# GpSimd queue: the layer loop's loads of the small per-layer parameters and router constants

A Trainium2 kernel in raw Bass, reviewed for correctness before it was run.

## The reference

~~~python
import jax, jax.numpy as jnp
from jax import lax
import numpy as np
D_MODEL = 1024
BATCH = 1
SEQ = 128
DEPTH = 2
DEC_BATCH = 1
DEC_SEQ = 256
PAST_LEN = 128
GRID_W = 64
N_Q_HEADS = 8
N_KV_HEADS = 2
GQA_GROUP = N_Q_HEADS // N_KV_HEADS
HEAD_DIM = 64
AXIS_DIM = HEAD_DIM // 2
ATTN_WIDTH = N_Q_HEADS * HEAD_DIM
KV_WIDTH = N_KV_HEADS * HEAD_DIM
ROPE_THETA = 10000.0
Q_BLOCK = 128
HGRN_HEADS = 4
HGRN_K = 128
HGRN_V = 128
HGRN_WIDTH = HGRN_HEADS * HGRN_K
HGRN_CHUNK = 64
N_EXPERTS = 16
N_GROUPS = 4
EXPERTS_PER_GROUP = N_EXPERTS // N_GROUPS
TOP_K = 2
D_FF = 512
EPS = 1e-6
IN_WIDTHS = (ATTN_WIDTH, KV_WIDTH, KV_WIDTH, HGRN_WIDTH, HGRN_WIDTH, HGRN_WIDTH, HGRN_WIDTH, HGRN_WIDTH, D_MODEL, D_MODEL)
IN_COLS = ATTN_WIDTH + 2 * KV_WIDTH + 5 * HGRN_WIDTH + 2 * D_MODEL
kernel_name = 'hybrid_gqa_hgrn2_moe_diffusion_step'
F32 = jnp.float32
def split_points():
    pts, acc = [], 0
    for w in IN_WIDTHS[:-1]:
        acc += w
        pts.append(acc)
    return pts
def rms_norm(x, w):
    xf = x.astype(F32)
    y = xf * lax.rsqrt(jnp.mean(xf * xf, axis=-1, keepdims=True) + EPS)
    return (y * w.astype(F32)).astype(x.dtype)
def modulation(silu_cond, w_mod_l, b_mod_l):
    m = silu_cond @ w_mod_l + b_mod_l
    return jnp.split(m[:, None, :], 6, axis=-1)
def modulate(x, w, shift, scale):
    return rms_norm(x, w) * (1 + scale) + shift
def axial_rope_tables(n_tokens):
    rows = n_tokens // GRID_W
    row_ids = jnp.repeat(jnp.arange(rows), GRID_W).astype(F32)
    col_ids = jnp.tile(jnp.arange(GRID_W), rows).astype(F32)
    inv_freq = ROPE_THETA ** (-jnp.arange(0, AXIS_DIM, 2, dtype=F32) / AXIS_DIM)
    ang_r = row_ids[:, None] * inv_freq[None, :]
    ang_c = col_ids[:, None] * inv_freq[None, :]
    ang = jnp.concatenate([ang_r, ang_r, ang_c, ang_c], axis=-1)
    return jnp.cos(ang), jnp.sin(ang)
def apply_axial_rope(x, cos, sin):
    quarter = AXIS_DIM // 2
    def rot_half(u):
        return jnp.concatenate([-u[..., quarter:], u[..., :quarter]], axis=-1)
    rotated = jnp.concatenate([rot_half(x[..., :AXIS_DIM]), rot_half(x[..., AXIS_DIM:])], axis=-1)
    return (x.astype(F32) * cos + rotated.astype(F32) * sin).astype(x.dtype)
def block_attention(q, k, v):
    b, hkv, g, t, hd = q.shape
    nb = t // Q_BLOCK
    qb = q.reshape(b, hkv, g, nb, Q_BLOCK, hd).transpose(3, 0, 1, 2, 4, 5)
    kf, vf = k.astype(F32), v.astype(F32)
    scale = hd ** -0.5
    def one_block(qblk):
        s = jnp.einsum('bhgqd,bhkd->bhgqk', qblk.astype(F32), kf) * scale
        p = jax.nn.softmax(s, axis=-1)
        return jnp.einsum('bhgqk,bhkd->bhgqd', p, vf).astype(q.dtype)
    out = lax.map(one_block, qb)
    return out.transpose(1, 2, 3, 0, 4, 5).reshape(b, hkv * g, t, hd)
def hgrn_chunk_scan(q, k, v, log_f, s0):
    b, h, t, _ = q.shape
    dv = v.shape[-1]
    nc = t // HGRN_CHUNK
    def to_chunks(a):
        return a.reshape(b, h, nc, HGRN_CHUNK, a.shape[-1]).transpose(2, 0, 1, 3, 4).astype(F32)
    incl = jnp.tril(jnp.ones((HGRN_CHUNK, HGRN_CHUNK), dtype=bool))[:, :, None]
    def step(state, blk):
        qc, kc, vc, gc = blk
        bcum = jnp.cumsum(gc, axis=2)
        o_inter = jnp.einsum('bhck,bhkv->bhcv', qc * jnp.exp(bcum), state)
        diff = bcum[:, :, :, None, :] - bcum[:, :, None, :, :]
        decay = jnp.exp(jnp.where(incl, diff, -jnp.inf))
        scores = jnp.einsum('bhtk,bhsk,bhtsk->bhts', qc, kc, decay)
        o_intra = jnp.einsum('bhts,bhsv->bhtv', scores, vc)
        b_last = bcum[:, :, -1:, :]
        k_dec = kc * jnp.exp(b_last - bcum)
        new_state = jnp.exp(b_last[:, :, 0, :])[..., None] * state + jnp.einsum('bhsk,bhsv->bhkv', k_dec, vc)
        return new_state, o_inter + o_intra
    s_final, o = lax.scan(step, s0.astype(F32), (to_chunks(q), to_chunks(k), to_chunks(v), to_chunks(log_f)))
    return o.transpose(1, 2, 0, 3, 4).reshape(b, h, t, dv), s_final
def layer_lower_bounds(lb_logits):
    p = jax.nn.softmax(lb_logits.astype(F32), axis=0)
    return jnp.cumsum(p, axis=0) - p[0:1]
def hgrn_branch(h_q, h_ff, h_fb, h_i, h_g, lb_f, lb_b, hnorm_w, s0_f, s0_b):
    b, t, _ = h_q.shape
    def heads(a, d):
        return a.reshape(b, t, HGRN_HEADS, d).transpose(0, 2, 1, 3)
    q = heads(jax.nn.silu(h_q.astype(F32)), HGRN_K) * (HGRN_K ** -0.5)
    v = heads(h_i.astype(F32), HGRN_V)
    def gates(hf, lb):
        f = lb + (1.0 - lb) * jax.nn.sigmoid(hf.astype(F32))
        return heads(1.0 - f, HGRN_K), heads(jnp.log(f), HGRN_K)
    k_f, lf_f = gates(h_ff, lb_f)
    k_b, lf_b = gates(h_fb, lb_b)
    o_f, s_f = hgrn_chunk_scan(q, k_f, v, lf_f, s0_f)
    def flip(a):
        return jnp.flip(a, axis=2)
    o_b, s_b = hgrn_chunk_scan(flip(q), flip(k_b), flip(v), flip(lf_b), s0_b)
    o = o_f + flip(o_b)
    o = rms_norm(o, hnorm_w) * jax.nn.silu(heads(h_g.astype(F32), HGRN_V))
    o = o.transpose(0, 2, 1, 3).reshape(b, t, HGRN_WIDTH).astype(h_q.dtype)
    return o, s_f, s_b
def token_mixer(h, lw, rope, ctx):
    b, t, _ = h.shape
    a_q, a_k, a_v, h_q, h_ff, h_fb, h_i, h_g, g_attn, g_hgrn = jnp.split(h @ lw['w_in'], split_points(), axis=-1)
    q = rms_norm(a_q.reshape(b, t, N_Q_HEADS, HEAD_DIM), lw['q_norm']).transpose(0, 2, 1, 3)
    k = rms_norm(a_k.reshape(b, t, N_KV_HEADS, HEAD_DIM), lw['k_norm']).transpose(0, 2, 1, 3)
    v = a_v.reshape(b, t, N_KV_HEADS, HEAD_DIM).transpose(0, 2, 1, 3)
    if ctx is None:
        keys, vals = k, v
        s0_f = jnp.zeros((b, HGRN_HEADS, HGRN_K, HGRN_V), F32)
        s0_b = jnp.zeros((b, HGRN_HEADS, HGRN_K, HGRN_V), F32)
    else:
        ctx_k, ctx_v, s0_f, s0_b = ctx
        cos, sin = rope
        q = apply_axial_rope(q, cos, sin)
        k = apply_axial_rope(k, cos, sin)
        keys = jnp.concatenate([k, ctx_k.astype(k.dtype)], axis=2)
        vals = jnp.concatenate([v, ctx_v.astype(v.dtype)], axis=2)
    attn = block_attention(q.reshape(b, N_KV_HEADS, GQA_GROUP, t, HEAD_DIM), keys, vals)
    attn = attn.transpose(0, 2, 1, 3).reshape(b, t, ATTN_WIDTH)
    rec, s_f, s_b = hgrn_branch(h_q, h_ff, h_fb, h_i, h_g, lw['lb_f'], lw['lb_b'], lw['hnorm'], s0_f, s0_b)
    merged = (jax.nn.sigmoid(g_attn) * (attn @ lw['w_br_attn'])
              + jax.nn.sigmoid(g_hgrn) * (rec @ lw['w_br_hgrn']))
    return merged @ lw['w_out'], (k, v, s_f, s_b)
def moe_ffn(h, lw):
    b, t, d = h.shape
    xt = h.reshape(b * t, d)
    scores = jax.nn.sigmoid((xt @ lw['w_router']).astype(F32))
    sel = scores + lw['b_router'].astype(F32)
    grp_score = lax.top_k(sel.reshape(-1, N_GROUPS, EXPERTS_PER_GROUP), TOP_K)[0].sum(-1)
    best = jnp.argmax(grp_score, axis=-1)
    in_group = (jnp.arange(N_EXPERTS) // EXPERTS_PER_GROUP)[None, :] == best[:, None]
    _, idx = lax.top_k(jnp.where(in_group, sel, -jnp.inf), TOP_K)
    w = jnp.take_along_axis(scores, idx, axis=-1)
    w = w / jnp.sum(w, axis=-1, keepdims=True)
    gates = jnp.sum(jax.nn.one_hot(idx, N_EXPERTS, dtype=F32) * w[..., None], axis=1)
    act = jax.nn.silu(jnp.einsum('nd,edf->nef', xt, lw['w_gate'])) * jnp.einsum('nd,edf->nef', xt, lw['w_up'])
    y = jnp.einsum('nef,efd->nd', act * gates[..., None].astype(act.dtype), lw['w_down'])
    return y.reshape(b, t, d)
def run_layer(x, silu_cond, lw, rope, ctx):
    sh1, sc1, g1, sh2, sc2, g2 = modulation(silu_cond, lw['w_mod'], lw['b_mod'])
    out, ctx_tensors = token_mixer(modulate(x, lw['norm1'], sh1, sc1), lw, rope, ctx)
    x = x + g1 * out
    x = x + g2 * moe_ffn(modulate(x, lw['norm2'], sh2, sc2), lw)
    return x, ctx_tensors
def setup_inputs(seed: int = 0) -> dict:
    key = jax.random.key(seed)
    ks = jax.random.split(key, 32)
    def nrm(k, shape, scale=1.0):
        return jax.random.normal(k, shape, F32) * scale
    return {
        'x_prompt': nrm(ks[0], (BATCH, SEQ, D_MODEL)),
        'x_sample': nrm(ks[1], (DEC_BATCH, DEC_SEQ, D_MODEL)),
        'cache_k': nrm(ks[2], (DEC_BATCH, DEPTH, N_KV_HEADS, PAST_LEN, HEAD_DIM)),
        'cache_v': nrm(ks[3], (DEC_BATCH, DEPTH, N_KV_HEADS, PAST_LEN, HEAD_DIM)),
        'state_fwd': nrm(ks[4], (DEC_BATCH, DEPTH, HGRN_HEADS, HGRN_K, HGRN_V), 0.5),
        'state_bwd': nrm(ks[5], (DEC_BATCH, DEPTH, HGRN_HEADS, HGRN_K, HGRN_V), 0.5),
        'c': nrm(ks[6], (DEC_BATCH, D_MODEL)),
        'c_ctx': nrm(ks[7], (D_MODEL,)),
        'norm1_w': 1.0 + nrm(ks[8], (DEPTH, D_MODEL), 0.02),
        'norm2_w': 1.0 + nrm(ks[9], (DEPTH, D_MODEL), 0.02),
        'w_mod': nrm(ks[10], (DEPTH, D_MODEL, 6 * D_MODEL), 0.5 * D_MODEL ** -0.5),
        'b_mod': nrm(ks[11], (DEPTH, 6 * D_MODEL), 0.02),
        'w_in': nrm(ks[12], (DEPTH, D_MODEL, IN_COLS), D_MODEL ** -0.5),
        'q_norm_w': 1.0 + nrm(ks[13], (DEPTH, HEAD_DIM), 0.02),
        'k_norm_w': 1.0 + nrm(ks[14], (DEPTH, HEAD_DIM), 0.02),
        'hgrn_lb_fwd': 1.0 + nrm(ks[15], (DEPTH, HGRN_WIDTH), 0.1),
        'hgrn_lb_bwd': 1.0 + nrm(ks[16], (DEPTH, HGRN_WIDTH), 0.1),
        'hgrn_norm_w': 1.0 + nrm(ks[17], (DEPTH, HGRN_V), 0.02),
        'w_br_attn': nrm(ks[18], (DEPTH, ATTN_WIDTH, D_MODEL), ATTN_WIDTH ** -0.5),
        'w_br_hgrn': nrm(ks[19], (DEPTH, HGRN_WIDTH, D_MODEL), HGRN_WIDTH ** -0.5),
        'w_out': nrm(ks[20], (DEPTH, D_MODEL, D_MODEL), D_MODEL ** -0.5),
        'w_router': nrm(ks[21], (D_MODEL, N_EXPERTS), D_MODEL ** -0.5),
        'b_router': nrm(ks[22], (N_EXPERTS,), 0.01),
        'w_exp_gate': nrm(ks[23], (DEPTH, N_EXPERTS, D_MODEL, D_FF), D_MODEL ** -0.5),
        'w_exp_up': nrm(ks[24], (DEPTH, N_EXPERTS, D_MODEL, D_FF), D_MODEL ** -0.5),
        'w_exp_down': nrm(ks[25], (DEPTH, N_EXPERTS, D_FF, D_MODEL), D_FF ** -0.5),
    }
def reference(x_prompt, x_sample, cache_k, cache_v, state_fwd, state_bwd, c, c_ctx,
              norm1_w, norm2_w, w_mod, b_mod, w_in, q_norm_w, k_norm_w, hgrn_lb_fwd, hgrn_lb_bwd,
              hgrn_norm_w, w_br_attn, w_br_hgrn, w_out, w_router, b_router,
              w_exp_gate, w_exp_up, w_exp_down):
    lb_f_all = layer_lower_bounds(hgrn_lb_fwd)
    lb_b_all = layer_lower_bounds(hgrn_lb_bwd)
    def layer_weights(l):
        return {'norm1': norm1_w[l], 'norm2': norm2_w[l], 'w_mod': w_mod[l], 'b_mod': b_mod[l],
                'w_in': w_in[l], 'q_norm': q_norm_w[l], 'k_norm': k_norm_w[l],
                'lb_f': lb_f_all[l], 'lb_b': lb_b_all[l], 'hnorm': hgrn_norm_w[l],
                'w_br_attn': w_br_attn[l], 'w_br_hgrn': w_br_hgrn[l], 'w_out': w_out[l],
                'w_router': w_router, 'b_router': b_router,
                'w_gate': w_exp_gate[l], 'w_up': w_exp_up[l], 'w_down': w_exp_down[l]}
    silu_ctx = jax.nn.silu(c_ctx)[None, :]
    xp = x_prompt
    ks_out, vs_out, sf_out, sb_out = [], [], [], []
    for l in range(DEPTH):
        xp, (kc, vc, sf, sb) = run_layer(xp, silu_ctx, layer_weights(l), None, None)
        ks_out.append(kc)
        vs_out.append(vc)
        sf_out.append(sf)
        sb_out.append(sb)
    new_cache_k = jnp.stack(ks_out, axis=1)
    new_cache_v = jnp.stack(vs_out, axis=1)
    new_state_fwd = jnp.stack(sf_out, axis=1)
    new_state_bwd = jnp.stack(sb_out, axis=1)
    rope = axial_rope_tables(x_sample.shape[1])
    silu_c = jax.nn.silu(c)
    xs = x_sample
    for l in range(DEPTH):
        ctx = (cache_k[:, l], cache_v[:, l], state_fwd[:, l], state_bwd[:, l])
        xs, _ = run_layer(xs, silu_c, layer_weights(l), rope, ctx)
    return (xp, xs, new_cache_k, new_cache_v, new_state_fwd, new_state_bwd)
_drawn_inputs = setup_inputs
def setup_inputs(seed=0):
    import zlib
    import numpy as np
    out = dict(_drawn_inputs(seed))
    spreads = {}
    factors = {'cache_k': 3.142,
     'state_fwd': 8.0,
     'state_bwd': 8.0,
     'norm1_w': 2.798,
     'q_norm_w': 8.0,
     'k_norm_w': 2.86,
     'hgrn_norm_w': 4.239}
    for name, (base, spread) in spreads.items():
        noise = np.random.default_rng([zlib.crc32(name.encode()), seed]).standard_normal(out[name].shape)
        drawn = base * np.exp(spread * noise) if base else spread * noise
        out[name] = __import__('jax').numpy.asarray(drawn.astype(out[name].dtype))
    for name, factor in factors.items():
        out[name] = (out[name] * factor).astype(out[name].dtype)
    return out
~~~

## The kernel before

This version deadlocked:

~~~text
DeadlockException: Deadlock detected!
simulate(): machine quiescent with 34 timeline(s) still parked — deadlock:
  core 0 I-1217: parked on SemWait { wait: SyncWait { sync_type: semaphore, id: 143, ant_name: Some("qk_T"), wait_mode: sem_ge_imm, wait_value: Some(5), wait_reg: None }, receive_overhead_ns: 8 }
  core 0 I-1218: parked on DeviceAcquire { device: Engine { engine: Activation, component: WAIT_STAGE }, role: OTHER, parts: DeviceParts { mask: 65535, mode: 0 } }
  core 0 I-1220: parked on DeviceAcquire { device: Engine { engine: Activation, component: WAIT_STAGE }, role: OTHER, parts: DeviceParts { mask: 65535, mode: 0 } }
  core 0 I-2961: parked on SemWait { wait: SyncWait { sync_type: semaphore, id: 143, ant_name: Some("qk_T"), wait_mode: sem_ge_imm, wait_value: Some(1), wait_reg: None }, receive_overhead_ns: 7 }
  core 0 I-2963: parked on DeviceAcquire { device: Engine { engine: DVE, component: WAIT_STAGE }, role: OTHER, parts: DeviceParts { mask: 65535, mode: 0 } }
  core 0 I-2965: parked on DeviceAcquire { device: Engine { engine: DVE, component: WAIT_STAGE }, role: OTHER, parts: DeviceParts { mask: 65535, mode: 0 } }
  core 0 I-2967: parked on DeviceAcquire { device: Engine { engine: DVE, component: WAIT_STAGE }, role: OTHER, parts: DeviceParts { mask: 65535, mode: 0 } }
  core 0 I-5251: parked on DeviceAcquire { device: Engine { engine: PE, component: WAIT_STAGE }, role: OTHER, parts: DeviceParts { mask: 65535, mode: 0 } }
[cut]
~~~

Parts that the change does not touch are left out, as marked.

~~~python
from contextlib import ExitStack
import numpy as np
import concourse.bass as bass
from concourse import mybir
F32 = mybir.dt.float32
I32 = mybir.dt.int32
U8 = mybir.dt.uint8
ALU = mybir.AluOpType
ACT = mybir.ActivationFunctionType
AX = mybir.AxisListType
P = 128
D = 1024
KC = D // P
NT = 3
TOK = NT * P
DEPTH = 2
NQ, NKV, HD = 8, 2, 64
HH, HK = 4, 128
SEG = HH * NT
NE, NG, EPG = 16, 4, 4
FF = 512
BLK = 64
EPS = 1e-6
GRID_W = 64
ROPE_THETA = 10000.0
MAX_EXTRA = 12
YROWS = (NE + MAX_EXTRA) * BLK
XROWS = YROWS + BLK
FAR = 10000.0
NLOAD = NE - 2
MODS = 12
MOD_FIRST = 4
MOD_BEHIND = {"hq": 4, "fb": 6}
MOD_LEV = 8
COL_MODS = [0, 1, 2, 3, 12, 13, 14, 15]
ROW_MODS = [m for m in range(DEPTH * MODS) if m not in COL_MODS]
# ... lines 37 to 45 left out
MIX_UNITS = [mix_units(L) for L in range(DEPTH)]
MIX_SLOTS = 4
NU = [len(u) for u in MIX_UNITS]
UNIT_NO = [{u: n for n, u in enumerate(units)} for units in MIX_UNITS]
LAST_GROUP = {"q": NT - 1, "kv": NT - 1, "hq": HH - 1, "ff": HH - 1, "fb": HH - 1, "i": NT - 1, "g": NT - 1,
# ... lines 51 to 75 left out
GROUPS = [groups(L) for L in range(DEPTH)]
ALL_GROUPS = [(L, g) for L in range(DEPTH) for g in GROUPS[L]]
GROUP_NO = {lg: n for n, lg in enumerate(ALL_GROUPS)}
# ... lines 79 to 85 left out
UNIT_SLOT = [unit_slots(L)[0] for L in range(DEPTH)]
SLOT_LOADS = [[UNIT_SLOT[L].count(s) for s in range(9)] for L in range(DEPTH)]
EXPERT_LOADS = [8] * 3 + [7] * 3 + [1] * 3
FIRST_EXPERTS = [sorted(range(MIX_SLOTS), key=lambda s: unit_slots(L)[1][s]) + [4, 5] for L in range(DEPTH)]
def held_before(L, n):
    return max(i for i in range(n) if UNIT_SLOT[L][i] == UNIT_SLOT[L][n])
ATT_STEPS = 4 * NT
ATT_AT = {g: k for k, g in enumerate([("hq", 3)] + [("ff", h) for h in range(HH)] + [("fb", h) for h in range(HH)]
                                     + [("i", t) for t in range(NT)] + [("g", 0), ("g", 1)])}
NLEV = 7
LEV_STEPS = NLEV + 1
LEV_TILES = LEV_STEPS * NT
O_BANK = (6, 7, 2)
SMALL_LOADS = 16 * 9
# ... lines 100 to 103 left out
NCONST = 784
def shape_constants():
# ... lines 106 to 120 left out
    sign = np.tile(np.repeat([-1.0, 1.0], 16), 2).astype(np.float32)
# ... lines 122 to 131 left out
def build(nc, a, o):
    y_prompt, y_sample, new_k, new_v, new_sf, new_sb = o
    mod_scr = nc.dram_tensor("mod_scr", [DEPTH, 2, 6 * D], F32, kind="Internal").ap()
    y_scr = nc.dram_tensor("y_scr", [YROWS, D], F32, kind="Internal").ap()
    x_scr = nc.dram_tensor("x_scr", [XROWS, D], F32, kind="Internal").ap()
    with ExitStack() as ctx:
        def sb(name, shape, dt=F32):
            return ctx.enter_context(nc.sbuf_tensor(name, shape, dt))
        def sem(name):
            return ctx.enter_context(nc.semaphore(name))
# ... lines 142 to 176 left out
        S = ring[:, 4:6, :].rearrange("p a b -> p (a b)")
        Q = S[:, 0:1536].rearrange("p (t c) -> p t c", t=NT)
# ... lines 179 to 184 left out
        PT = S[:, 7168:7936].rearrange("p (u k) -> p u k", u=2)
        AT = S[:, 1536:3072].rearrange("p (s t) -> p s t", s=SEG)
        E = [S[:, 3072:4608], S[:, 4608:6144]]
        orow = E[1].rearrange("p (t c) -> p t c", t=NT)
        MB = modb[:, 0:2].rearrange("p a b c -> p (a b c)")
        attnT = MB[:, 0:1536].rearrange("p (r t) -> p r t", r=4)
        W = [S[:, 6144:7680], MB[:, 1536:3072]]
        LR = (E, W)
# ... lines 193 to 234 left out
        pG = [ctx.enter_context(nc.psum_tensor(f"pG{i}", [P, 512], F32)) for i in range(2)]
        pS = ctx.enter_context(nc.psum_tensor("pS", [P, 2, 512], F32))
        pX = [ctx.enter_context(nc.psum_tensor(f"pX{i}", [P, 512], F32)) for i in range(4)]
# ... lines 238 to 243 left out
        lb_ready = sem("lb_ready")
        small_in = sem("small_in")
        x_in = sem("x_in")
        zeroed = sem("zeroed")
# ... lines 248 to 324 left out
        e_P = sem("e_P")
        e_gather = sem("e_gather")
        e_xT01 = sem("e_xT01")
        x_zero = sem("x_zero")
        x_put = sem("x_put")
        x_got = [sem("x_got0"), sem("x_got1")]
        xo_first = sem("xo_first")
        xo_got = sem("xo_got")
        e_xTp = sem("e_xTp")
        e_xT = sem("e_xT")
        e_gate = sem("e_gate")
        e_up = sem("e_up")
        e_silu = sem("e_silu")
        e_act = sem("e_act")
        e_aTp = sem("e_aTp")
        e_aT = sem("e_aT")
        e_down = sem("e_down")
        e_y = sem("e_y")
        e_ydma = [sem("e_ydma0"), sem("e_ydma1")]
        v_pe = sem("v_pe")
        v_dve = sem("v_dve")
        v_act = sem("v_act")
        v_dma = sem("v_dma")
        y_all = sem("y_all")
        yg_in = [sem(f"yg_in{t}") for t in range(NT)]
        x_done = sem("x_done")
        dve_own = sem("dve_own")
        pool_own = sem("pool_own")
        out_done = sem("out_done")
        block = ctx.enter_context(nc.Block())
        def loads_before(L, s):
            return sum(SLOT_LOADS[l][s] + EXPERT_LOADS[s] for l in range(L))
        def landed_n(L, name):
            n = UNIT_NO[L][name]
            s = UNIT_SLOT[L][n]
            return s, 16 * (loads_before(L, s) + UNIT_SLOT[L][:n].count(s) + 1)
        def landed_e(L, s, p):
            return 16 * (loads_before(L, s) + SLOT_LOADS[L][s]) + (p + 1) * 16
        def gno(L, name):
            return GROUP_NO[L, name]
        EVAC = {
            "mod": lambda L, i: (mod_evac, i + 1),
            "ms": lambda L, i: (ms_evac, ROW_MODS.index(i) + 1),
            "mc": lambda L, i: (mc_evac, COL_MODS.index(i) + 1),
            "q": lambda L, i: (qkv_evac, 2 * NT * L + i + 1),
            "kv": lambda L, i: (qkv_evac, 2 * NT * L + NT + i + 1),
            "hq": lambda L, i: (hgq_ready, HH * L + i + 1),
            "ff": lambda L, i: (f_sig, 2 * HH * L + i + 1),
            "fb": lambda L, i: (f_sig, 2 * HH * L + HH + i + 1),
            "i": lambda L, i: (vrow_ready, NT * L + i + 1),
            "g": lambda L, i: (sg_mul, NT * L + i + 1),
            "ga": lambda L, i: (ga_ready, KC * L + i + 1),
            "wba": lambda L, i: (wba_done, KC * L + i + 1),
            "gh": lambda L, i: (gh_ready, KC * L + i + 1),
            "wbh": lambda L, i: (wbh_done, KC * L + i + 1),
            "wo": lambda L, i: (wo_evac, 2 * NT * L + i + 1),
        }
        def mod_parts(m):
            return modb[:, 2, 0, 512 * (m % 2):512 * (m % 2 + 1)]
        def mods_stored(m, parity):
            return 32 * len([i for i in ROW_MODS if i < m and i % 2 == parity])
        def bc(ap, shape, axis):
            return ap.unsqueeze(axis).broadcast_to(shape)
        @block.sync
        def _(sp):
            sp.dma_start(prow[0:8, :], a["c_ctx"].rearrange("(k c) -> k c", k=8)).then_inc(setup_in, 16)
            sp.dma_start(prow[8:16, :], a["c"].rearrange("b (k c) -> (b k) c", k=8)).then_inc(setup_in, 16)
            for d, n in enumerate(("hgrn_lb_fwd", "hgrn_lb_bwd")):
                sp.dma_start(prow[16 + 8 * d:24 + 8 * d, :],
                             a[n].rearrange("l (h c) -> (l h) c", h=HH)).then_inc(setup_in, 16)
            sp.dma_start(prow[32:48, :], a["norm1_w"].rearrange("l (k c) -> (l k) c", k=KC)).then_inc(setup_in, 16)
            sp.dma_start(const[:, :], a["consts"]).then_inc(setup_in, 16)
            ov = sp.alloc_register("sp_further")
            sp.reg_mov(ov, 0)
            def unit(L, name):
                s = UNIT_SLOT[L][UNIT_NO[L][name]]
                kind, i = name
                dst = ring[:, s, :].rearrange("p (k n) -> p k n", k=KC)
                if kind == "mod":
                    c0 = 512 * (i % MODS)
                    src = a["w_mod"][i // MODS].rearrange("(k p) n -> p k n", p=P)[:, :, c0:c0 + 512]
                elif kind == "wba" or kind == "wbh":
                    dst = ring[:, s, :].rearrange("p (k n) -> p k n", k=4)
                    src = a["w_br_attn" if kind == "wba" else "w_br_hgrn"][L].rearrange("(k p) n -> p k n", p=P)
                elif kind == "wo":
                    src = a["w_out"][L].rearrange("(k p) n -> p k n", p=P)[:, :, 512 * i:512 * (i + 1)]
                else:
                    width = 256 if kind == "kv" else 512
                    c0 = COL0[name]
                    dst = dst[:, :, 0:width]
                    src = a["w_in"][L].rearrange("(k p) n -> p k n", p=P)[:, :, c0:c0 + width]
                sp.dma_start(dst, src).then_inc(landed[s], 16)
            def expert(L, e, s0, part):
                if part < 2:
                    src = a[("w_exp_gate", "w_exp_up")[part]][L, e, :, :].rearrange("(p k) n -> p (k n)", p=P)
                    dst = weights[s0 + part]
                else:
                    src = a["w_exp_down"][L, e, :, :].rearrange("(a p c) n -> p a (c n)", a=2, p=P)
                    dst = weights[s0 + part].rearrange("p (a m) -> p a m", a=2)
                return sp.dma_start(dst, src).then_inc(landed[s0 + part], 16)
            def count_further(e):
                sp.reg_add(ov, ov, sp.value_load(nov[0:1, bass.ds(e, 1)], min_val=0, max_val=5))
            def further_done(e, gate_and_up=False):
                count_further(e)
                sp.wait_ge(v_pe, sp.snap(ov) * 4 + (V0 - 2 if gate_and_up else V0))
            for L in range(DEPTH):
                for n, name in enumerate(MIX_UNITS[L]):
                    if n >= MIX_SLOTS:
                        sp.wait_ge(group, gno(L, last_group(MIX_UNITS[L][held_before(L, n)])) + 1)
                    elif L > 0:
                        if n == 0:
                            sp.wait_ge(e_down, L * NE - 1)
                            further_done(NE - 2)
                        if n == 2:
                            sp.wait_ge(yg_in[NT - 1], 32 * L)
                        if n == 1:
                            sp.wait_ge(e_down, L * NE)
                            further_done(NE - 1)
                    unit(L, name)
                    if (L, name) == (0, ("ff", 0)):
                        sp.wait_ge(zeroed, 1)
                        for i, r in enumerate(range(NE * BLK, YROWS, P)):
                            sp.dma_start(y_scr[r:r + P, :].rearrange("p (a c) -> p a c", a=4),
                                         bc(zeros, [P, 4, 256], 1)).then_inc((*e_ydma, v_dma)[i % 3], 16)
                    if (L, name) == (0, ("wo", 1)):
                        for r in range(0, XROWS - BLK, P):
                            sp.dma_start(x_scr[r:r + P, :].rearrange("p (a c) -> p a c", a=4),
                                         bc(zeros, [P, 4, 256], 1)).then_inc(x_zero, 16)
                        sp.dma_start(x_scr[XROWS - BLK:XROWS, :].rearrange("p (a c) -> p a c", a=4),
                                     bc(zeros[0:BLK, :], [BLK, 4, 256], 1)).then_inc(x_zero, 16)
                for slot in FIRST_EXPERTS[L]:
                    if slot < MIX_SLOTS:
                        last = max(n for n in range(NU[L]) if UNIT_SLOT[L][n] == slot)
                        sp.wait_ge(group, gno(L, last_group(MIX_UNITS[L][last])) + 1)
                    elif slot == MIX_SLOTS:
                        sp.wait_ge(x_mid, 2 * NT * (L + 1))
                        if L == 0:
                            for s in (*e_ydma, v_dma):
                                sp.wait_ge(s, Y0)
                            sp.wait_ge(x_zero, X0)
                    expert(L, slot // 3, 3 * (slot // 3), slot % 3)
                sp.wait_ge(h_ready, NT * (2 * L + 2))
                expert(L, 2, 6, 0)
                sp.wait_ge(rt_log, L + 1)
                expert(L, 2, 6, 1)
                sp.wait_ge(route_ready, L + 1)
                sp.wait_ge(e_gather, 2 * (L + 1))
                sp.wait_ge(x_put, 16 * 2 * NT * (L + 1))
                expert(L, 2, 6, 2)
                def behind(p, c0, c):
                    n, e, s0 = p * 2 + c0, p * 2 + c, 3 * ((c + 1) % 2)
                    sp.wait_ge(e_gate, p * 2 + (L * NE + c0 + 1))
                    further_done(n, gate_and_up=True)
                    expert(L, e, s0, 0)
                    sp.wait_ge(e_up, p * 2 + (L * NE + c0 + 1))
                    expert(L, e, s0, 1)
                    sp.wait_ge(e_down, p * 2 + (L * NE + c0 + 1))
                    sp.wait_ge(v_pe, sp.snap(ov) * 4 + V0)
                    expert(L, e, s0, 2)
                behind(0, 0, 3)
                behind(0, 1, 4)
                count_further(2)
                with sp.Fori(1, 6) as p:
                    behind(p, 1, 3)
                    behind(p, 2, 4)
                behind(6, 1, 3)
            sp.wait_ge(x_done, NT * (DEPTH - 1) + 1)
            sp.dma_start(y_prompt[0], xs[:, 0, :]).then_inc(out_done, 16)
            for t in range(1, NT):
                sp.wait_ge(x_done, NT * (DEPTH - 1) + t + 1)
                sp.dma_start(y_sample[0, (t - 1) * P:t * P, :], xs[:, t, :]).then_inc(out_done, 16)
            sp.wait_ge(out_done, 16 * NT)
            sp.wait_ge(st_stored, 16 * 2 * DEPTH)
            sp.wait_ge(kv_stored, 16 * 2 * DEPTH)
        @block.gpsimd
        def _(pool):
            own = [0]
            def link(ins):
                own[0] += 1
                ins.then_inc(pool_own, 1)
                pool.wait_ge(pool_own, own[0])
            def load_norm(L):
                pool.dma_start(nw[:, :], a["norm2_w"][L:L + 1, :].broadcast_to([P, D])).then_inc(nw_in, 16)
            def load_mod(L, v, dst, s):
                for cnd in range(2):
                    src = mod_scr[L, cnd:cnd + 1, v * D:(v + 1) * D]
                    pool.dma_start(modb[:, dst, cnd, :], src.broadcast_to([P, D])).then_inc(s, 16)
            def mean_root(s, n, stat0, width, done):
                pool.wait_ge(s, n)
                return pool.tensor_tensor(stat[:, stat0:stat0 + width], stat[:, stat0:stat0 + width],
                                          half[:, 0:width], ALU.pow).then_inc(done, 1)
            pool.wait_ge(zeroed, 1)
            for L in range(DEPTH):
                pool.dma_start(brow[0:6 * D // P, L, :], a["b_mod"][L].rearrange("(r c) -> r c", c=P)).then_inc(layer_in, 16)
            for L in range(DEPTH):
                for t in range(NT):
                    mean_root(ms_done, 2 * NT * L + t + 1, t, 1, rstd_done)
                if L == 0:
                    pool.wait_ge(landed[3], 16)
                for n, (dst, name, w) in enumerate(((qnw, "q_norm_w", HD), (knw, "k_norm_w", HD), (hnw, "hgrn_norm_w", HK))):
                    for L in range(DEPTH):
                        pool.dma_start(dst[:, L, :], a[name][L:L + 1, :].broadcast_to([P, w])).then_inc(small_in, 16)
                pool.dma_start(wr[:, :, :], a["w_router"].rearrange("(p k) e -> p k e", p=P)).then_inc(small_in, 16)
                pool.dma_start(br[:, :], a["b_router"].rearrange("(a e) -> a e", a=1).broadcast_to([P, NE])).then_inc(small_in, 16)
                pool.dma_start(masks[:, :, :].rearrange("p s t -> p (s t)"), a["masks"]).then_inc(small_in, 16)
                pool.wait_ge(h_ready, 2 * NT * L + NT)
                ck = a["cache_k"][0, L].rearrange("g k d -> k g d")
                for u in range(2):
                    pool.dma_start(Kd[:, 3, :, u, :], ck).then_inc(ctx_in, 16)
                pool.dma_start(Vt[:, 3, :].rearrange("p (g d) -> p g d", g=NKV),
                               a["cache_v"][0, L].rearrange("g k d -> k g d")).then_inc(ctx_in, 16)
                for d, n in enumerate(("state_fwd", "state_bwd")):
                    pool.dma_start(St[:, d, :, :], a[n][0, L].rearrange("h k v -> k h v")).then_inc(ctx_in, 16)
                load_norm(L)
                for n in range(2 * NT):
                    isq, t = n < NT, n % NT
                    heads = NQ if isq else NKV
                    r0 = 16 + 8 * n
                    mean_root(qk_ms, 2 * NT * L + n + 1, r0, heads, pool_own)
                    own[0] += 1
                    pool.wait_ge(pool_own, own[0])
                    x = Q[:, t, :].rearrange("p (h d) -> p h d", h=NQ) if isq else Kd[:, t, :, 0, :]
                    w = (qnw if isq else knw)[:, L, :]
                    link(pool.tensor_tensor(x, x, bc(stat[:, r0:r0 + heads], [P, heads, HD], 2), ALU.mult))
                    last = pool.tensor_tensor(x, x, bc(w, [P, heads, HD], 1), ALU.mult)
                    if t > 0:
                        link(last)
                        cos = const[:, C_COS + HD * (t - 1):C_COS + HD * t]
                        sin = const[:, C_SIN + HD * (t - 1):C_SIN + HD * t].rearrange("p (a b c) -> p a b c", a=2, b=2)
                        A = scratch[:, 0:HD * heads].rearrange("p (h d) -> p h d", h=heads)
                        B = scratch[:, 512:512 + HD * heads].rearrange("p (h d) -> p h d", h=heads)
                        x5 = x.rearrange("p h (a b c) -> p h a b c", a=2, b=2)
                        B5 = B.rearrange("p h (a b c) -> p h a b c", a=2, b=2)
                        pool.tensor_tensor(A, x, bc(cos, [P, heads, HD], 1), ALU.mult)
                        for b in range(2):
                            last = pool.tensor_tensor(B5[:, :, :, b, :], x5[:, :, :, 1 - b, :],
                                                      bc(sin[:, :, b, :], [P, heads, 2, 16], 1), ALU.mult)
                        link(last)
                        last = pool.tensor_tensor(x, A, B, ALU.add)
                    if not isq:
                        link(last)
                        last = pool.tensor_scalar(Kd[:, t, :, 1, :], x, 1.0, None, ALU.mult)
                    last.then_inc(qk_ready, 1)
                pool.wait_ge(at_outv, ATT_STEPS * (L + 1))
                pool.wait_ge(C_ready, 2 * (L + 1))
                for s in range(1, LEV_STEPS):
                    m = 64 >> (s - 1)
                    if s >= 2:
                        pool.wait_ge(lv_mm, LEV_TILES * L + NT * (s - 1))
                    base, mid = [], []
                    for d in range(2):
                        base.append(Cs[d][:, :, 1 - d:129 - d].rearrange("p s (b u m) -> p s b u m", u=2, m=m))
                        mids = Cs[d][:, :, m:m + 128 - 2 * m + 1:2 * m] if m < 64 else Cs[d][:, :, 64:65]
                        mid.append(mids.unsqueeze(3).broadcast_to([P, SEG, 64 // m, m]))
                    left, right = (x.rearrange("p (s b u m) -> p s b u m", s=SEG, u=2, m=m) for x in LR[s % 2])
                    pool.tensor_tensor(left[:, :, :, 0, :], mid[0], base[0][:, :, :, 0, :], ALU.subtract)
                    pool.tensor_tensor(left[:, :, :, 1, :], base[1][:, :, :, 1, :], mid[1], ALU.subtract).then_inc(lv_D, 1)
                    pool.tensor_tensor(right[:, :, :, 0, :], mid[1], base[1][:, :, :, 0, :], ALU.subtract)
                    pool.tensor_tensor(right[:, :, :, 1, :], base[0][:, :, :, 1, :], mid[0], ALU.subtract).then_inc(lv_D, 1)
                for d, dst in ((0, E[0]), (1, W[0])):
                    pool.wait_ge(lv_mm, LEV_TILES * L + NT * (LEV_STEPS - 1 + d))
                    end = Cs[d][:, :, 128:129].broadcast_to([P, SEG, P])
                    pool.tensor_tensor(dst.rearrange("p (s t) -> p s t", s=SEG), end, Cs[d][:, :, 1 - d:129 - d],
                                       ALU.subtract).then_inc(fin_D, 1)
                for t in range(NT):
                    pool.wait_ge(sg_mul, NT * L + t + 1)
                    s4 = sg[:, t, :].rearrange("p (h v) -> p h v", h=HH)
                    pool.tensor_tensor(s4, s4, bc(hnw[:, L, :], [P, HH, HK], 1), ALU.mult).then_inc(sg_ready, 1)
                for t in range(NT):
                    mean_root(o_ms, NT * L + t + 1, 64 + 4 * t, HH, o_rstd)
                for b in range(2):
                    pool.wait_ge(mod_stored[b], mods_stored(MOD_LEV * (L + 2), b))
                load_mod(L, 2, 2, gate_in)
                pool.wait_ge(group, gno(L, ("wba", KC - 1)) + 1)
                pool.wait_ge(o_mm, NT * (L + 1))
                pool.wait_ge(st_ready, 4 * (L + 1))
                load_mod(L, 3, 0, mods_in)
                load_mod(L, 4, 1, mods_in)
                for t in range(NT):
                    mean_root(ms_done, NT * (2 * L + 1) + t + 1, t, 1, rstd_done)
                pool.wait_ge(x_mid, 2 * NT * (L + 1))
                load_mod(L, 5, 2, gate_in)
                pool.wait_ge(x_zero, X0)
                pool.wait_ge(route_ready, L + 1)
                for t in range(NT):
                    for c in range(2):
                        pool.indirect_dma_start(x_scr[:, :], bass.IndirectOffsetOnAxis(ap=idx[:, c, t:t + 1], axis=0),
                                                hrow[:, t, :], None).then_inc(x_put, 16)
                pool.wait_ge(x_put, 16 * 2 * NT * (L + 1))
                def load_rows(row, dst, s):
                    for hf in range(2):
                        pool.dma_start(dst[BLK * hf:BLK * (hf + 1), :],
                                       x_scr[bass.ds(row, BLK), 512 * hf:512 * (hf + 1)]).then_inc(s, 16)
                for j in range(2):
                    load_rows((2 + j) * BLK, xrow[j], x_got[j])
                load_rows(NE * BLK, xrow_o, xo_first)
                with pool.Fori(1, NLOAD // 2) as p:
                    for j in range(2):
                        pool.wait_ge(e_xTp, p * 2 + (NLOAD * L + j - 1))
                        load_rows(p * (2 * BLK) + (2 + j) * BLK, xrow[j], x_got[j])
                pool.wait_ge(y_all, L + 1)
                for t in range(NT):
                    for c in range(2):
                        pool.indirect_dma_start(results[:, t, c, :], None, y_scr[:, :],
                                                bass.IndirectOffsetOnAxis(ap=idx[:, c, t:t + 1], axis=0)
                                                ).then_inc(yg_in[t], 16)
        @block.scalar
        def _(act):
            def sync_group(L, name):
                act.wait_ge(group, gno(L, name) + 1)
                return bank[gno(L, name) % 2]
            act.sem_inc(e_silu, 1)
            act.sem_inc(e_y, 1)
            act.sem_inc(xo_got, 1)
            act.wait_ge(setup_in, 16 * 6)
            act.activation(prow[0:16, :], prow[0:16, :], ACT.Silu).then_inc(prow_silu, 1)
            act.wait_ge(lb_ready, 1)
            act.activation(lbe[:, 1:3, :], lbe[:, 1:3, :], ACT.Exp).then_inc(lb_ready, 1)
            act.wait_ge(landed[0], 16)
            act.dma_start(xs[:, 0, :], a["x_prompt"][0]).then_inc(x_in, 16)
            act.dma_start(xs[:, 1:3, :], a["x_sample"][0].rearrange("(t p) c -> p t c", p=P)).then_inc(x_in, 16)
            further = act.alloc_register("act_further")
            further_l = act.alloc_register("act_further_layer")
            act.reg_mov(further, 0)
            def mod_copy(L, m):
                ps = sync_group(L, ("mod", m))
                if m - 2 in COL_MODS:
                    act.wait_ge(group, gno(0, ("mc", m - 2)) + 1)
                elif m >= 2:
                    act.wait_ge(mod_stored[m % 2], mods_stored(m, m % 2))
                act.copy(mod_parts(m), ps).then_inc(mod_evac, 1)
            def mod_store(L, m):
                ps = sync_group(L, ("ms", m))
                r = 32 * (m % 2)
                act.copy(mod_parts(m)[r:r + 32, :], ps[r:r + 32, :]).then_inc(ms_evac, 1)
                act.wait_ge(ms_evac, ROW_MODS.index(m) + 1)
                for cnd in range(2):
                    dst = mod_scr[m // MODS, cnd:cnd + 1, 512 * (m % MODS):512 * (m % MODS + 1)]
                    act.dma_start(dst, mod_parts(m)[r + 16 * cnd:r + 16 * cnd + 1, :]).then_inc(mod_stored[m % 2], 16)
            def mods_behind(L, kind):
                if L == 0 and kind in MOD_BEHIND:
                    m = MOD_BEHIND[kind]
                    mod_copy(L, m)
                    mod_copy(L, m + 1)
                    mod_store(L, m)
                    mod_store(L, m + 1)
            def hT_half(n, t):
                act.wait_ge(hT_made, 2 * NT * n + 2 * t + 2)
                act.copy(hT[:, 4:8, t * P:(t + 1) * P],
                         bank[3 + 2 * t].rearrange("p (k t) -> p k t", k=4)).then_inc(hT_a, 1)
            def scale_y(L, t):
                act.wait_ge(yg_in[t], 32 * (L + 1))
                y0 = results[:, t, 0, :]
                act.activation(y0, y0, ACT.Identity, scale=wgt[:, 0, t:t + 1]).then_inc(y_scaled, 1)
            def norm1_square(L, t):
                if L == 0:
                    act.wait_ge(x_in, 32)
                else:
                    act.wait_ge(x_done, NT * (L - 1) + t + 1)
                act.activation(gen[:, D * (2 * NT + t):D * (2 * NT + t + 1)], xs[:, t, :], ACT.Square,
                               accum_out=stat[:, t:t + 1]).then_inc(sq_done, 1)
            def norm1_out(L, t):
                cnd = min(t, 1)
                act.wait_ge(hT_made, 2 * NT * 2 * L + 2 * t + 2)
                act.wait_ge(mc_evac, MOD_FIRST * (L + 1))
                for k in range(4, KC):
                    ins = act.activation(hT[:, k, t * P:(t + 1) * P], bank[3 + 2 * t][:, P * (k - 4):P * (k - 3)],
                                         ACT.Identity, bias=modT[:, L, 0, k, cnd:cnd + 1],
                                         scale=modT[:, L, 1, k, cnd:cnd + 1])
                ins.then_inc(hT_a, 1)
            def norm2(L):
                for t in range(NT):
                    act.wait_ge(x_mid, 2 * NT * L + 2 * t + 2)
                    act.activation(hrow[:, t, :], xs[:, t, :], ACT.Square,
                                   accum_out=stat[:, t:t + 1]).then_inc(sq_done, 1)
                    if t > 0:
                        hT_half(2 * L + 1, t - 1)
                hT_half(2 * L + 1, NT - 1)
            def att(L, k):
                if k < ATT_STEPS:
                    nk = P if k % NT == 0 else 3 * P
                    c0 = 80 + 8 * (k % 2)
                    act.wait_ge(at_max, ATT_STEPS * L + k + 1)
                    if k >= 2:
                        act.wait_ge(at_PT, ATT_STEPS * L + k - 1)
                    for u in range(2):
                        act.activation(prob[:, k % 2, u, 0:nk], bank[2 + u][:, 0:nk], ACT.Exp,
                                       bias=stat[:, c0 + 2 + u:c0 + 3 + u], scale=float(HD) ** -0.5,
                                       accum_out=stat[:, c0 + 4 + u:c0 + 5 + u]).then_inc(at_exp, 1)
                if 1 <= k <= ATT_STEPS:
                    nk = P if (k - 1) % NT == 0 else 3 * P
                    act.wait_ge(at_PT, ATT_STEPS * L + k)
                    if k >= 2:
                        act.wait_ge(at_out, ATT_STEPS * L + k - 1)
                    act.copy(PT[:, 1, 0:nk], bank[5][:, 0:nk]).then_inc(at_PTa, 1)
            def lev(L, s):
                if s < LEV_STEPS:
                    for side in range(2):
                        act.wait_ge(lv_D, 2 * (NLEV * L + s - 1) + side + 1)
                        x = LR[s % 2][side]
                        act.activation(x, x, ACT.Exp).then_inc(lv_E, 1)
            for L in range(DEPTH):
# ... lines 727 to 870 left out
        def _(dve):
# ... lines 872 to 1026 left out
            for L in range(DEPTH):
                if L == 0:
# ... lines 1029 to 1038 left out
                    mod_cols(3)
                    dve.wait_ge(small_in, SMALL_LOADS)
                else:
                    dve.wait_ge(gate_in, 16 * 4 * L)
# ... lines 1043 to 1191 left out
                def ranks(out, x, n):
                    xv = x.rearrange("p (n i) -> p n i", i=4)
                    xi = xv.unsqueeze(2).broadcast_to([P, n, 4, 4])
                    xj = xv.unsqueeze(3).broadcast_to([P, n, 4, 4])
                    a4 = cmp1[:, 0:16 * n].rearrange("p (n j i) -> p n j i", j=4, i=4)
                    b4 = cmp2[:, 0:16 * n].rearrange("p (n j i) -> p n j i", j=4, i=4)
# ... lines 1198 to 1229 left out
                dve.tensor_copy(cnt, bank[4][:, NT * NE:NT * NE + NE])
                link(dve.tensor_tensor(Pm[:, :, :, :], iota.unsqueeze(1).unsqueeze(1).broadcast_to([P, NT, 2, BLK]),
                                       posm[:, :, 0:2].unsqueeze(3).broadcast_to([P, NT, 2, BLK]),
                                       ALU.is_equal))
                dve.sem_inc(e_P, 1)
# ... lines 1235 to 1288 left out
        def _(pe):
# ... lines 1290 to 1308 left out
            def mod(L, m):
# ... lines 1310 to 1317 left out
                for q in range(4):
                    r = 4 * (m % MODS) + q
                    ins = pe.matmul(ps[32 * q:32 * q + 32, P * q:P * (q + 1)], ident[:, r:r + 1].broadcast_to([P, 32]),
                                    brow[:, m // MODS, :], start=False, stop=True)
                finish_group(ins)
# ... lines 1323 to 1646 left out
_INS = ["x_prompt", "x_sample", "cache_k", "cache_v", "state_fwd", "state_bwd", "c", "c_ctx", "norm1_w", "norm2_w",
        "w_mod", "b_mod", "w_in", "q_norm_w", "k_norm_w", "hgrn_lb_fwd", "hgrn_lb_bwd", "hgrn_norm_w", "w_br_attn",
        "w_br_hgrn", "w_out", "w_router", "b_router", "w_exp_gate", "w_exp_up", "w_exp_down"]
_OUTS = [(1, P, D), (1, 2 * P, D), (1, DEPTH, NKV, P, HD), (1, DEPTH, NKV, P, HD),
         (1, DEPTH, HH, HK, HK), (1, DEPTH, HH, HK, HK)]
def kernel(**inputs):
# ... lines 1653 to 1658 left out
    def given(name, a):
        arrays[f"in_{name}_dram"] = a
        aps[name] = nc.dram_tensor(f"in_{name}_dram", a.shape, _mybir.dt.from_np(a.dtype), kind="ExternalInput").ap()
# ... lines 1662 to 1666 left out
    outs = [nc.dram_tensor(f"out_{i}_dram", s, F32, kind="ExternalOutput").ap() for i, s in enumerate(_OUTS)]
# ... lines 1668 to 1671 left out
~~~

## The change

The GpSimd program issues the small parameter loads (q, k and HGRN norm weights for both layers, router weight and bias, and the level masks) after the first norm's statistics and behind the fourth weight unit, so that they do not delay the first large weight loads. The inner loop that walks the layers of each norm weight now has its own index, so the surrounding layer loop keeps its `L` for the waits and loads that follow. The deadlock in layer 0 should disappear, and both layers should run with the counts the other engines expect.

~~~diff
--- before.py
+++ after.py
@@ -521,10 +521,10 @@
                     mean_root(ms_done, 2 * NT * L + t + 1, t, 1, rstd_done)
                 if L == 0:
                     pool.wait_ge(landed[3], 16)
                 for n, (dst, name, w) in enumerate(((qnw, "q_norm_w", HD), (knw, "k_norm_w", HD), (hnw, "hgrn_norm_w", HK))):
-                    for L in range(DEPTH):
-                        pool.dma_start(dst[:, L, :], a[name][L:L + 1, :].broadcast_to([P, w])).then_inc(small_in, 16)
+                    for l in range(DEPTH):
+                        pool.dma_start(dst[:, l, :], a[name][l:l + 1, :].broadcast_to([P, w])).then_inc(small_in, 16)
                 pool.dma_start(wr[:, :, :], a["w_router"].rearrange("(p k) e -> p k e", p=P)).then_inc(small_in, 16)
                 pool.dma_start(br[:, :], a["b_router"].rearrange("(a e) -> a e", a=1).broadcast_to([P, NE])).then_inc(small_in, 16)
                 pool.dma_start(masks[:, :, :].rearrange("p s t -> p (s t)"), a["masks"]).then_inc(small_in, 16)
                 pool.wait_ge(h_ready, 2 * NT * L + NT)
~~~

## The check

The check is the build for the chip, then a run in the instruction-level simulator with its race detector on. The run must end, and the outputs must be finite and agree with the reference within bounds. The ways it can end:

A. it passes
B. a data race: two accesses to the same memory (SBUF, PSUM or DRAM) that nothing orders, a PSUM bank conflict among them
C. a semaphore race: a wait that different increments can meet, or an increment or clear that is not ordered with a wait and can change what the wait sees
D. deadlock or hang: instructions wait on each other for ever, whether the build finds the cycle, the simulator stops, or the run times out
E. NaN or inf turns up in an output or on the way
F. wrong values: finite, but they differ from the reference by more than the check allows
G. a read of memory that was never written or still holds another tile's data, or an access out of bounds
H. the build refuses the kernel: no space, an operand or instruction that the hardware rules do not allow, or a check of the builder such as low-precision accumulation
I. the chip stops the program with an error

## The review, before the run

**The old stall.** In the old text the inner `for L in range(DEPTH)` left `L = 1` during the first outer trip. `pool.wait_ge(h_ready, 2 * NT * L + NT)` then asked for 9 where layer 0 needs 3. Pool stopped there, `qk_ready` never came, and ACT and DVE parked on `qk_T`, as the dump shows. With `l`, the first trip waits for 3 and the second for 9. All later counts in the Pool body (`qk_ms`, `lv_mm`, `at_outv`, `y_all`) use the right `L` again. This cause of deadlock is closed.

**Layer 0, small loads.** Three names times two layers give 6 DMAs, and `wr`, `br` and `masks` make 9. That is 144 on `small_in`, equal to `SMALL_LOADS = 16 * 9`. DVE waits for it with `dve.wait_ge(small_in, SMALL_LOADS)` inside `if L == 0`. Pool has no wait of its own, but its `mean_root(qk_ms, ...)` waits on work that follows that DVE wait. The first reads of `qnw` and `knw` are therefore ordered. The old dump shows DVE already past this point, so the `landed[3]` wait and the `small_in` wait do not lock each other.

**Layer 1, small loads.** This place deserves the least trust. Only `pool.wait_ge(landed[3], 16)` is under `if L == 0:`. The `for n, (dst, name, w)` loop and the loads of `wr`, `br` and `masks` stand at the indentation of the layer loop's body, so they run on both trips. On the second trip nine more DMAs rewrite `qnw`, `knw`, `hnw`, `wr`, `br` and `masks`, taking `small_in` from 144 to 288.

No visible line waits for 288. The only visible wait has the constant 144 and sits in the `L == 0` branch; DVE's `else` branch waits for `gate_in`. In layer 1 Pool issues the rewrite of `qnw[:, 1, :]`, then waits for `h_ready >= 9`, `qk_ms >= 7` and its own `pool_own`. It then reads `w = (qnw if isq else knw)[:, L, :]` in `tensor_tensor(x, x, bc(w, ...), ALU.mult)`.

None of those semaphores is raised by the reload. Issuing a DMA and reading from the same engine is not an ordering: the Trainium skill's "DMA: Bandwidth & Descriptors" page makes the full completion increment the only evidence that the data has landed. The DMA write and the Pool read of `qnw` are unordered. The same holds for `knw`.

The bytes rewritten equal those already there, so values would probably survive. A detector that goes by order does not look at values. The `ctx_in` loads behind them on the same queue do not help, since Pool does not wait for them before it reads `qnw`.

**Write after layer-0 reads.** The second batch is issued after `mean_root(ms_done, 2 * NT * L + t + 1, ...)` for all three tiles of layer 1. Those follow `x_done` of layer 0, hence its norms, router and scan. This direction looks safe.

**Semaphore use of `small_in`.** The 144 wait can be met only by the first nine DMAs, because the second nine are issued long after it passed. No semaphore race.

**Shapes and indices.** `dst[:, l, :]` takes `a[name][l:l + 1, :].broadcast_to([P, w])` with widths 64, 64 and 128. The index `l` is 0 or 1, in bounds. No cast and no PSUM is involved.

**Other buffers.** `Kd[:, 3]`, `Vt[:, 3]` and `St` are loaded after `h_ready` of the right layer. `nw`, `modb` and the gather and expert waits are unchanged. No new instruction kind appears, so the builder has nothing new to refuse.

**Residual doubt.** A wait on the second batch in the omitted lines could order it. A constant named `SMALL_LOADS` used under `if L == 0` makes that unlikely.

Chances: A 8%, B 82%, C 2%, D 4%, E 0.5%, F 2%, G 1%, H 0.3%, I 0.2%.

Forecast: B.

## The result

The version failed with a data race.

~~~text
RaceCondition: Single-core race (core 0)
READ(qnw) without proper synchronization with prior op WRITE(qnw) that updates small_in to 176, but this READ only waited on small_in >= 144. The prior op is SDMA packets on SWDGE queue 0 (qPoolDynamic) engines 0,1,2,3,4,5,6,7,8,9,10,11,12,13,14,15 (#68 on engine 0).
Prior Instruction I-921 :  PL DMACopy out=[dt.float32@qnw_set+64:[[128, 128], [1, 64]]] in=[dt.float32@in_q_norm_w_dram_set+64:[[0, 128], [1, 64]]] queue=qPoolDynamic mode=Copy oob_is_err=True cce_op=AluOpType.bypass single_packet=False ant_dge_precooked=False  update:S[small_in]+=16
Current Instruction I-941 :  PL TensorTensor wait:S[pool_own]>=25 out=[dt.float32@ring_set+16384:[[24576, 128], [1, 512]]] in=[dt.float32@ring_set+16384:[[24576, 128], [1, 512]], dt.float32@qnw_set+64:[[128, 128], [0, 8], [1, 64]]] op=AluOpType.mult  update:S[qk_ready]++1
~~~

## The repair

A later version passed the same check. Against the failing version:

~~~diff
--- before.py
+++ after.py
@@ -515,24 +515,24 @@
                                           half[:, 0:width], ALU.pow).then_inc(done, 1)
             pool.wait_ge(zeroed, 1)
             for L in range(DEPTH):
                 pool.dma_start(brow[0:6 * D // P, L, :], a["b_mod"][L].rearrange("(r c) -> r c", c=P)).then_inc(layer_in, 16)
             for L in range(DEPTH):
                 for t in range(NT):
                     mean_root(ms_done, 2 * NT * L + t + 1, t, 1, rstd_done)
                 if L == 0:
                     pool.wait_ge(landed[3], 16)
-                for n, (dst, name, w) in enumerate(((qnw, "q_norm_w", HD), (knw, "k_norm_w", HD), (hnw, "hgrn_norm_w", HK))):
-                    for l in range(DEPTH):
-                        pool.dma_start(dst[:, l, :], a[name][l:l + 1, :].broadcast_to([P, w])).then_inc(small_in, 16)
-                pool.dma_start(wr[:, :, :], a["w_router"].rearrange("(p k) e -> p k e", p=P)).then_inc(small_in, 16)
-                pool.dma_start(br[:, :], a["b_router"].rearrange("(a e) -> a e", a=1).broadcast_to([P, NE])).then_inc(small_in, 16)
-                pool.dma_start(masks[:, :, :].rearrange("p s t -> p (s t)"), a["masks"]).then_inc(small_in, 16)
+                    for n, (dst, name, w) in enumerate(((qnw, "q_norm_w", HD), (knw, "k_norm_w", HD), (hnw, "hgrn_norm_w", HK))):
+                        for l in range(DEPTH):
+                            pool.dma_start(dst[:, l, :], a[name][l:l + 1, :].broadcast_to([P, w])).then_inc(small_in, 16)
+                    pool.dma_start(wr[:, :, :], a["w_router"].rearrange("(p k) e -> p k e", p=P)).then_inc(small_in, 16)
+                    pool.dma_start(br[:, :], a["b_router"].rearrange("(a e) -> a e", a=1).broadcast_to([P, NE])).then_inc(small_in, 16)
+                    pool.dma_start(masks[:, :, :].rearrange("p s t -> p (s t)"), a["masks"]).then_inc(small_in, 16)
                 pool.wait_ge(h_ready, 2 * NT * L + NT)
                 ck = a["cache_k"][0, L].rearrange("g k d -> k g d")
                 for u in range(2):
                     pool.dma_start(Kd[:, 3, :, u, :], ck).then_inc(ctx_in, 16)
                 pool.dma_start(Vt[:, 3, :].rearrange("p (g d) -> p g d", g=NKV),
                                a["cache_v"][0, L].rearrange("g k d -> k g d")).then_inc(ctx_in, 16)
                 for d, n in enumerate(("state_fwd", "state_bwd")):
                     pool.dma_start(St[:, d, :, :], a[n][0, L].rearrange("h k v -> k h v")).then_inc(ctx_in, 16)
                 load_norm(L)
~~~

## Why

**The fault.** The change fixed the clobbered `L`, but left the small parameter loads at the indentation of the layer loop's body. Only `pool.wait_ge(landed[3], 16)` stands under `if L == 0:`. The loads of `qnw`, `knw`, `hnw`, `wr`, `br` and `masks` therefore run on both trips of `for L in range(DEPTH)`.

**The semaphore arithmetic.** One trip issues three names times two layers, which is six DMAs, and then `wr`, `br` and `masks`. That is nine DMAs and 144 on `small_in`, equal to `SMALL_LOADS = 16 * 9`.

The second trip begins at 144. Its first DMA (`qnw`, `l = 0`) takes the count to 160 and its second (`qnw`, `l = 1`) to 176. The tool names exactly that write: "updates small_in to 176", into `qnw_set+64`, from offset 64 of `q_norm_w`, which is row 1.

**The reading instruction.** I-941 waits for `pool_own` to reach 25, and that can be counted out:
- In layer 0 each of the six `n` adds one for `mean_root` and one for the first `link`, which makes 12.
- The four trips with `t > 0` add two links each, which makes 8.
- The three key trips add one each. Layer 0 ends at 23.
- In layer 1, `n = 0` adds `mean_root` (24) and the link on the `stat` multiply (25).

The instruction after that is `last = pool.tensor_tensor(x, x, bc(w, [P, heads, HD], 1), ALU.mult)` for the first query tile of layer 1. It reads `qnw[:, 1, :]` eight times over and raises `qk_ready`, as the tool prints.

**Why nothing orders the two.** Between the DMA and the read, Pool waits only for `h_ready`, `qk_ms` and `pool_own`. No reload raises any of these. The one visible wait on `small_in` is `dve.wait_ge(small_in, SMALL_LOADS)` in DVE's `L == 0` branch. It reaches Pool through later DVE work and covers 144, the first batch. The tool says the same: the read "only waited on small_in >= 144". Issuing the DMA from the reading engine's own queue does not help. The Trainium skill's "DMA: Bandwidth & Descriptors" page makes arrival of the full completion increment the evidence that the data has landed.

**Why it surfaced now.** In the version before, Pool stopped in the first trip at `h_ready` with `L = 1`, asking for 9 instead of 3. The second batch was never issued. Curing the deadlock let the run reach it.

**The repair.** It indents the `for n, (dst, name, w)` loop and the three loads after it under `if L == 0:`. The second batch no longer exists, so `small_in` ends at 144 and the existing wait covers every load. Nothing is lost, because one batch already fills both layers' rows through `l`, and `wr`, `br` and `masks` do not depend on the layer. This is a cure, not a silencing. Every changed line differs only in indentation. The name `l`, kept from the change, plays no part in removing the race but still protects the outer `L`.

**Not settled.** The run reports one conflict. Reloads of `knw`, `hnw`, `wr`, `br` and `masks` had the same form, but whether each would have been flagged is not run. Keeping both batches with a wait for 288 before layer 1's reads is not run either.

## On a chip

Probably only the checker objects: the second batch copies the same input rows over the bytes the first batch left there, so a read before or after the write would give the same values. This rests on the code shown. No chip run is shown, and the skill page does not treat a read that overlaps a write of equal bytes.

## The review in hindsight

The forecast was right. The deciding step was reading the indentation: "Only `pool.wait_ge(landed[3], 16)` is under `if L == 0:`", followed by the count to 288 against a single wait of 144. The review named `qnw[:, 1, :]` and the multiply that reads it, and the tool reported that pair.

It also closed off the likely excuses: the same engine issuing the DMA, later `ctx_in` loads on the same queue, and the fact that the rewritten bytes are equal.

It did not write out the count for that one reload: the second DMA of the second trip brings `small_in` to 176. Its `qk_ms >= 7` already pointed to layer 1's first query tile, the reader that the tool reported.

## What to carry to other kernels

When an index is renamed to stop it shadowing an outer loop's, check again what the outer loop now repeats: a one-time load inside it is issued on every trip. Count the DMA increments over all trips and compare the total with the largest value any reader waits for. A reload must be ordered ahead of the reads that follow it, even when it writes the same bytes and comes from the engine that reads them. When a deadlock is cured, trace the code behind the old stopping point as if it were new, since the earlier run never tested it.
